# A change to a kernel

A Trainium2 kernel in raw Bass. Each change is traced through the code before it is run; then its result is given, and at the end why.

## The inputs

From the reference program:

~~~python
D_MODEL = 1024
BATCH = 1
SEQ = 1024
DEPTH = 1
GRID_W = 64
MEM_TOKENS = 256
MLSTM_HEADS = 4
MLSTM_QK_DIM = 64
MLSTM_V_DIM = 128
MLSTM_CHUNK = 64
MLSTM_CONV = 5
NA_HEADS = 8
NA_HEAD_DIM = 32
NA_WIN_ROWS = 8
NA_WIN_COLS = 16
MEM_HEADS = 4
MEM_HEAD_DIM = 64
N_BRANCH = 3
D_FF = 4 * D_MODEL
EPS = 1e-6
MLSTM_QK_W = MLSTM_HEADS * MLSTM_QK_DIM
MLSTM_V_W = MLSTM_HEADS * MLSTM_V_DIM
NA_W = NA_HEADS * NA_HEAD_DIM
MEM_W = MEM_HEADS * MEM_HEAD_DIM
IN_SPLITS = (2 * MLSTM_QK_W, MLSTM_V_W, MLSTM_V_W, 2 * MLSTM_HEADS, 2 * MLSTM_HEADS,
             3 * NA_W, MEM_W, N_BRANCH * D_MODEL)
D_IN = sum(IN_SPLITS)
A_DK = 128
A_DV = 128
A_HEADS = D_MODEL // (2 * A_DV)
CONV_K = 4
B_DK = 128
B_DV = 128
B_HEADS = D_MODEL // (2 * B_DV)
ROPE_BASE = 10000.0
CHUNK = 64
N_GROUPS = 8
EXPERTS_PER_GROUP = 8
N_EXPERTS = N_GROUPS * EXPERTS_PER_GROUP
TOP_K = 2
D_EXPERT = 256
A_QK = A_HEADS * A_DK
A_V = A_HEADS * A_DV
A_CONV = 2 * A_QK + A_V
B_QK = B_HEADS * B_DK
def setup_inputs(seed=0):
    out = dict(first_inputs(seed))
    for name, value in second_inputs(seed + 1).items():
        if name != "x":
            out[name + "_2"] = value
    return out
def setup_inputs(seed=0):
    import zlib
    import numpy as np
    out = dict(_drawn_inputs(seed))
    spreads = {}
    factors = {'conv_b': 4.02,
     'b_igate': 8.0,
     'g_na_q': 4.163,
     'g_na_k': 4.412,
     'rpb': 4.382,
     'g_mem': 4.277,
     'g_mem_q': 4.787,
     'g_mem_k': 6.107,
     'attn_norm_2': 3.197,
     'norm_a_2': 6.521,
     'norm_b_2': 8.0,
     'ffn_norm_2': 4.17,
     'final_norm_2': 2.868}
    for name, (base, spread) in spreads.items():
        noise = np.random.default_rng([zlib.crc32(name.encode()), seed]).standard_normal(out[name].shape)
        drawn = base * np.exp(spread * noise) if base else spread * noise
        out[name] = jnp.asarray(drawn.astype(out[name].dtype))
    for name, factor in factors.items():
        out[name] = (out[name] * factor).astype(out[name].dtype)
    return out
~~~

## The kernel

This version passes the check below. Parts that the changes do not touch are left out, as marked.

~~~python
import itertools
import math
from contextlib import ExitStack
import numpy as np
import concourse.bass as bass
from concourse import mybir
ALU = mybir.AluOpType
ACT = mybir.ActivationFunctionType
AX = mybir.AxisListType
F32 = mybir.dt.float32
I32 = mybir.dt.int32
U32 = mybir.dt.uint32
F32R = mybir.dt.float32r
P = 128
BANK = 512
D = 1024
S = 1024
KT = D // P
TT = S // P
# ... lines 20 to 22 left out
M_HEADS, M_QK, M_V, M_CONV = 4, 64, 128, 5
NA_HEADS, NA_HD, GRID_W, WIN_R, WIN_C = 8, 32, 64, 8, 16
MEM_HEADS, MEM_HD = 4, 64
A_HEADS, A_CONV_K = 4, 4
# ... lines 27 to 30 left out
class Steps:
    def __init__(self, nc, ctx, name):
        self.sem = ctx.enter_context(nc.semaphore(name))
        self.count = 0
    def done(self, ins):
        ins.then_inc(self.sem, 1)
        self.count += 1
        return ins
    def settle(self, eng):
        eng.wait_ge(self.sem, self.count)
    def then_wait(self, eng, ins):
        self.done(ins)
        self.settle(eng)
class Chip:
    def __init__(self, nc, ctx, io):
        self.nc, self.io, self.ctx = nc, io, ctx
        self.psum = ctx.enter_context(nc.psum_tensor("banks", [P, 8, BANK], F32))
        self.raw = ctx.enter_context(nc.sbuf_tensor("raw_weights", [P, KT, HALF], F32))
# ... lines 49 to 57 left out
    def bank(self, i, n=BANK, parts=P):
        return self.psum[0:parts, i, 0:n]
    def sb(self, mem, name, shape, dt=F32):
        return mem.enter_context(self.nc.sbuf_tensor(name, shape, dt))
# ... lines 62 to 66 left out
    def sem(self, mem, name):
        return mem.enter_context(self.nc.semaphore(name))
# ... lines 69 to 77 left out
    def parts(self, j):
        return [self.split_ring[:, j % RING, i, :, :] for i in range(2)]
    def wide_parts(self, j):
        return [wide(p) for p in self.parts(j)]
    def split_chunk(self, dve, j):
        if j >= len(self.chunks):
            return
        upper, lower = self.parts(j)
        dve.wait_ge(self.raw_landed, 16 * (j + 1))
        if j >= RING:
            dve.wait_ge(self.used, j - RING + 1)
        take_upper(self.nc.vector, upper, self.raw[:, :, :]).then_inc(self.upper_done, 1)
        dve.wait_ge(self.upper_done, j + 1)
        take_lower(self.nc.vector, lower, self.raw[:, :, :], upper).then_inc(self.split_done, 1)
    def wait_split(self, pe, j):
        pe.wait_ge(self.split_done, j + 1)
# ... lines 94 to 107 left out
C_FFN = C_OUT + 4
C_IN2 = C_FFN + 32
# ... lines 110 to 153 left out
def first_norm(c, name, tiles, n_split, hT, needed, others, w_if):
    nc, n, upper = c.nc, len(tiles), hT[0]
    XS, XN, NB, SOON = 3, 2, 4, 4
    with ExitStack() as mem:
# ... lines 158 to 163 left out
        ss = c.sb(mem, name + "_ss", [P, n])
# ... lines 165 to 171 left out
        copied = c.sem(mem, name + "_copied")
# ... lines 173 to 175 left out
        V = Steps(nc, mem, name + "_dve_steps")
# ... lines 177 to 281 left out
class TileNorm:
# ... lines 283 to 285 left out
        self.ss, self.ms, self.rstd = (c.sb(mem, name + n, [P, TT]) for n in ("_ss", "_ms", "_rstd"))
# ... lines 287 to 295 left out
        self.copied = c.sem(mem, name + "_copied")
# ... lines 297 to 314 left out
    def scale(self, dve, i, x):
# ... lines 316 to 319 left out
    def turn(self, pe, i):
        pe.wait_ge(self.normed, i + 1)
        for g in range(2):
            b = 2 * i + g
            if b >= 4:
                pe.wait_ge(self.copied, b - 3)
            for k in range(4):
                last = self.c.nc.tensor.transpose(self.c.bank(b % 4)[:, k * P:(k + 1) * P],
                                                  self.row(i)[:, (4 * g + k) * P:(4 * g + k + 1) * P], self.c.k["ident"][:, :])
            last.then_inc(self.transposed, 1)
# ... lines 330 to 345 left out
        last = pe.matmul(out, acts[:, k, m * P:(m + 1) * P], w[:, k, :], start=(k == 0), stop=(k == kt - 1))
# ... lines 347 to 349 left out
        last = pe.matmul(out, w[:, k, c0:c0 + P], acts[:, k, t0:t0 + nt], start=(k == 0), stop=(k == kt - 1))
    return last
PASSES = ((0, 0), (0, 1), (1, 0))
def split_tokens(pe, bank, acts, pair, w, kt=KT):
    for a in range(2):
        m = 2 * pair + a
        for k in range(kt):
            for x, y in PASSES:
                last = pe.matmul(bank[:, a * HALF:(a + 1) * HALF], acts[x][:, k, m * P:(m + 1) * P].bitcast(F32R),
                                 w[y][:, k, :].bitcast(F32R), start=(k == 0 and x == y), stop=(k == kt - 1 and x == 1))
    return last
# ... lines 361 to 373 left out
def mlstm_inputs(c, hT, w_if, whole, qk_raw, qkT, v_sb, og, row, dec_row, m_dram, w_dram, stored):
    nc = c.nc
    PAD = M_CONV // 2
    with ExitStack() as mem:
        whole_back = c.sem(mem, "in1_whole_back")
        product = c.sem(mem, "in1_product")
        copied = c.sem(mem, "in1_copied")
# ... lines 381 to 392 left out
        I, X, T1, DCUM, A, M, W, WS = range(8)
        QK = [(2 * half + a, th) for half in range(2) for th in range(2) for a in range(2)]
# ... lines 395 to 399 left out
        def _(pe):
# ... lines 401 to 403 left out
            for i in range(EARLY_QK, 8):
                ch, th = QK[i]
# ... lines 406 to 423 left out
        def _(act):
            for i in range(24):
# ... lines 426 to 451 left out
                if i < 8:
                    ch, th = QK[i]
# ... lines 454 to 460 left out
        def _(dve):
# ... lines 462 to 501 left out
            for ch in range(4):
                if ch == 2:
                    c.split_chunk(dve, C_O)
                for i in range(M_CONV):
# ... lines 506 to 508 left out
                    else:
                        ins = nc.vector.scalar_tensor_tensor(qkT[:, ch, :], src, c.k["conv1"][:, ch, i:i + 1],
# ... lines 511 to 523 left out
def mlstm(c, qk_raw, qkT, v_sb, og, row, work, dec_row, m_dram, w_dram, stored, m_ring):
# ... lines 525 to 529 left out
    with ExitStack() as mem:
# ... lines 531 to 543 left out
        ss, ms, rstd = (part(TT, M_HEADS) for _ in range(3))
# ... lines 545 to 576 left out
        I, X, T1, DCUM, A, M, W, WS = range(8)
# ... lines 578 to 634 left out
                        last = nc.tensor.transpose(c.bank(6 + p % 2)[:, (2 * a + i) * P:(2 * a + i + 1) * P], qkT[:, 2 + i, chunk(j)], c.k["ident"][:, :])
# ... lines 636 to 640 left out
                    last = nc.tensor.transpose(c.bank(m - DONE)[:, h * P:(h + 1) * P], h_of(t, h), c.k["ident"][:, :])
# ... lines 642 to 644 left out
                    nc.tensor.transpose(c.bank(4)[:, which * 64 + m * 8:which * 64 + m * 8 + 8], row(r)[:, chunk(m)], c.k["ident"][0:8, 0:8])
# ... lines 646 to 691 left out
        def _(act):
            act.wait_ge(cols_ready, 2)
            def exps(n):
# ... lines 695 to 698 left out
                for h in range(M_HEADS):
                    last = nc.scalar.activation(weights[:, n % 4, place(h), :], m_ring[:, n % 4, h * P:(h + 1) * P], ACT.Exp,
                                                bias=a_col[:, j, 4 * d + h:4 * d + h + 1], scale=-1.0)
# ... lines 702 to 758 left out
        def _(dve):
# ... lines 760 to 809 left out
            def gate(m):
# ... lines 811 to 834 left out
def attention_inputs(c, whole, hT, memT, naT, v_na, qmT, kmT, v_mem):
# ... lines 836 to 842 left out
    NB, NR, NS, G = 6, 4, 3, 512 // NA_HD
    with ExitStack() as mem:
        raw = c.sb(mem, "at_raw", [P, NR, BANK])
        sq = c.sb(mem, "at_squares", [P, NS, BANK])
        ss = c.sb(mem, "at_ss", [P, n, G])
# ... lines 848 to 851 left out
        V = Steps(nc, mem, "at_dve_steps")
# ... lines 853 to 856 left out
        product = c.sem(mem, "at_product")
# ... lines 858 to 869 left out
        def _(pe):
            def turn(i):
                w = units[i][2]
                pe.wait_ge(normed, i + 1)
                if i >= 2:
                    pe.wait_ge(turned_copied, i - 1)
                for k in range(w // P):
                    last = nc.tensor.transpose(c.bank(NB + i % 2)[:, k * P:(k + 1) * P],
                                               raw[:, i % NR, k * P:(k + 1) * P], c.k["ident"][:, :])
                last.then_inc(turned, 1)
# ... lines 880 to 937 left out
        def _(dve):
# ... lines 939 to 956 left out
            for i, (j, m, w, hd, *_) in enumerate(units):
# ... lines 958 to 966 left out
                for lo, hi, q in ((0, 256, j != C_MEMKV), (256, 512, False)):
                    if lo < w:
                        v = raw[:, i % NR, lo:hi].rearrange("p (g d) -> p g d", d=hd)
                        r = rstd[:, i, lo // hd:hi // hd].unsqueeze(2).to_broadcast([P, 256 // hd, hd])
                        ins = nc.vector.scalar_tensor_tensor(v, v, hd ** -0.5 if q else 1.0, r, ALU.mult, ALU.mult)
# ... lines 972 to 982 left out
def attention(c, naT, v_na, qmT, kmT, v_mem, hnT, hcT, tables):
# ... lines 984 to 989 left out
    NS, NP, NT, MK = 3, 6, 2, MEM // P
# ... lines 991 to 996 left out
    with ExitStack() as mem:
# ... lines 998 to 1013 left out
        copied = c.sem(mem, "at_p_copied")
# ... lines 1015 to 1034 left out
        def _(pe):
# ... lines 1036 to 1054 left out
            def turn(u):
                pe.wait_ge(normed, u + 1)
                for i in range(banks_before[u], banks_before[u + 1]):
                    if i >= NT:
                        pe.wait_ge(copied, i - NT + 1)
                    for k in range(4):
                        if units[u][0] == "mem":
                            p = sc[:, u % NS, k // MK, k % MK * P:(k % MK + 1) * P]
                        else:
                            p = sc[:, u % NS, i - banks_before[u], k * P:(k + 1) * P]
                        last = nc.tensor.transpose(c.bank(4 + i % NT)[:, k * P:(k + 1) * P], p, c.k["ident"][:, :])
                    last.then_inc(turned, 1)
# ... lines 1067 to 1174 left out
def gated_branches(c, hT, branches, lowers, yT):
# ... lines 1176 to 1178 left out
    NB = 4
    with ExitStack() as mem:
# ... lines 1181 to 1186 left out
        gate = c.sb(mem, "br_gate", [P, 3, BANK])
# ... lines 1188 to 1283 left out
def project_norm(c, name, acts, j0, x_sb, residual, gain, whole=None, hT=None, keep=None, logits=None):
    nc = c.nc
    LAG = 3
    with ExitStack() as mem:
# ... lines 1288 to 1290 left out
        product = c.sem(mem, name + "_product")
        added = c.sem(mem, name + "_added")
        x_there = c.sem(mem, name + "_x_there")
        V = Steps(nc, mem, name + "_dve_steps")
# ... lines 1295 to 1427 left out
def ffn(c, hT, x_sb, uT, scratch, gain, x_rows):
    nc = c.nc
    LAG = 3
    with ExitStack() as mem:
        r = c.sb(mem, "ff_relu", [P, 2, BANK])
        norm = TileNorm(c, mem, "ff", scratch[:, 0:TileNorm.SLOTS, :], scratch[:, TileNorm.SLOTS, :])
        product = c.sem(mem, "ff_product")
# ... lines 1435 to 1438 left out
        V = Steps(nc, mem, "ff_dve_steps")
# ... lines 1440 to 1453 left out
        def _(pe):
            for f in range(QUARTERS):
                for i in range(16):
# ... lines 1457 to 1463 left out
                    split_channels(nc.tensor, c.bank(i % 8), hT, (i % 2) * BANK, BANK, c.parts(j), (i // 2 % 2) * P).then_inc(product, 1)
                for n in range(2):
                    for h in range(2):
# ... lines 1467 to 1470 left out
                        for m in range(TT):
# ... lines 1472 to 1476 left out
                            if h:
                                last.then_inc(product, 1)
# ... lines 1479 to 1485 left out
            for i in range(TT - LAG, TT):
                norm.turn(pe, i)
        @block.scalar
        def _(act):
            for f in range(QUARTERS):
                for i in range(16):
                    u = 16 * f + i
                    act.wait_ge(product, 32 * f + i + 1)
# ... lines 1494 to 1508 left out
        def _(dve):
            for f in range(QUARTERS):
                for i in range(16):
# ... lines 1512 to 1515 left out
                    if i == 0 and f:
                        dve.wait_ge(product, 32 * f)
                    V.then_wait(dve, nc.vector.tensor_tensor(square, square, square, ALU.mult))
                    split(dve, nc.vector, V, square, upper, lower).then_inc(squared, 1)
                    if i % 4 == 1:
                        c.split_chunk(dve, C_FFN + 8 * f + i // 4 + 1)
                for n in range(2):
                    last_pass = f == QUARTERS - 1 and n == 1
                    c.split_chunk(dve, C_FFN + 8 * f + 5 + 2 * n)
                    if last_pass:
                        c.split_chunk(dve, C_IN2)
                    for m in range(TT + LAG + 1 if last_pass else TT):
                        u = 16 * f + 8 * n + m
                        if m < TT:
                            dve.wait_ge(product, 32 * f + 16 + 8 * n + m + 1)
# ... lines 1531 to 1535 left out
                            nc.vector.tensor_tensor(x, x, c.bank(m), ALU.add).then_inc(added, 1)
                        if last_pass:
                            if m >= LAG + 1:
                                norm.lowers(dve, m - LAG - 1, hT[0], hT[1])
                            if 1 <= m <= TT:
# ... lines 1541 to 1547 stand in the diff
    with ExitStack() as mem:
        raw = c.sb(mem, "di_raw", [P, 2, PAD + S])
        cv = [conv[:, 2 * i:2 * i + 2, :] for i in range(2)]
        zeroed = c.sem(mem, "di_zeroed")
        wba_split = c.sem(mem, "di_beta_alpha_weights_split")
        w_ba = [c.sb(mem, "di_w_ba_" + n, [P, KT, 8])[:, :, :] for n in ("upper", "lower")]
        small_T = c.sb(mem, "di_beta_alpha_rows", [8, S])
        product = c.sem(mem, "di_product")
        copied = c.sem(mem, "di_copied")
        tap = Steps(nc, mem, "di_taps")
        conv_done = c.sem(mem, "di_conv_done")
        silu_done = c.sem(mem, "di_silu_done")
        turned = c.sem(mem, "di_turned")
# ... lines 1561 to 1568 stand in the diff
            c.load_chunks(sp, C_IN2 + 9)
        @block.tensor
        def _(pe):
            def turn(ch):
                pe.wait_ge(silu_done, ch + 1)
                for g in range(2):
                    b = 2 * ch + g
                    if b >= 4:
                        pe.wait_ge(turned_copied, b - 3)
                    for k in range(4):
                        last = nc.tensor.transpose(c.bank(NB + b % 4)[:, k * P:(k + 1) * P],
                                                   cv[ch % 2][:, g, k * P:(k + 1) * P], c.k["ident"][:, :])
                    last.then_inc(turned, 1)
            g = 0
            for ch in range(NCH):
                if ch % 2 == 0:
                    c.wait_split(pe, C_IN2 + ch // 2)
                for th in range(2):
                    if g >= NB:
                        pe.wait_ge(copied, g - NB + 1)
                    split_channels(nc.tensor, c.bank(g % NB), hT, th * BANK, BANK, c.parts(C_IN2 + ch // 2), ch % 2 * P).then_inc(product, 1)
# ... lines 1590 to 1603 stand in the diff
                for k in range(KT):
                    for x, y in PASSES:
                        last = nc.tensor.matmul(c.bank(g % NB, parts=8), w_ba[x][:, k, :].bitcast(F32R),
                                                hT[y][:, k, th * BANK:(th + 1) * BANK].bitcast(F32R),
# ... lines 1608 to 1617 stand in the diff
            def squares(ch):
                for g in range(2):
                    b = 2 * ch + g
                    act.wait_ge(turned_copied, b + 1)
                    for k in range(4):
                        if 4 * b + k:
                            act.wait_ge(squared, 4 * b + k)
                        nc.scalar.activation(junk[:, :], qkv[:, 4 * g + k, ch * P:(ch + 1) * P], ACT.Square,
                                             accum_out=ss[:, 4 * g + k, ch:ch + 1]).then_inc(squared, 1)
# ... lines 1627 to 1629 left out
            for ch in range(NCH):
                for th in range(2):
                    g = 2 * ch + th
                    act.wait_ge(product, g + 1)
                    if g % 4 == 3:
                        act.sem_inc(c.used, 1)
                    if ch >= 2 and th == 0:
                        act.wait_ge(conv_done, ch - 1)
                    nc.scalar.activation(raw[:, ch % 2, PAD + th * BANK:PAD + (th + 1) * BANK], c.bank(g % NB), ACT.Copy).then_inc(copied, 1)
                    if ch and th == 0:
                        silu(ch - 1)
# ... lines 1641 to 1660 stand in the diff
            def copy(ch):
                for g in range(2):
                    b = 2 * ch + g
                    dve.wait_ge(turned, b + 1)
                    nc.vector.tensor_copy(qkv[:, 4 * g:4 * g + 4, ch * P:(ch + 1) * P],
                                          c.bank(NB + b % 4).rearrange("p (a b) -> p a b", a=4)).then_inc(turned_copied, 1)
            for ch in range(NCH):
                if ch % 2 == 0:
                    c.split_chunk(dve, C_IN2 + ch // 2 + 1)
                if ch == 0:
                    wait_consts(c, dve)
                    split(dve, nc.vector, tap, c.k["w_ba"][:, :, :], w_ba[0], w_ba[1]).then_inc(wba_split, 1)
                dve.wait_ge(copied, 2 * ch + 2)
# ... lines 1674 to 1676 left out
                for i in range(A_CONV_K):
# ... lines 1678 to 1681 left out
                    else:
                        ins = nc.vector.scalar_tensor_tensor(dst, src, w, dst, ALU.mult, ALU.add)
                    if i < A_CONV_K - 1:
                        tap.then_wait(dve, ins)
                ins.then_inc(conv_done, 1)
# ... lines 1687 to 1696 stand in the diff
    return ap.rearrange("p (h d) -> p h d", d=G_DIM)
def per_head(col):
    return col.unsqueeze(2).to_broadcast([P, 4, G_DIM])
def same_for_heads(ap):
    return ap.unsqueeze(1).to_broadcast([P, 4, G_DIM])
def head(ap, h):
    return ap[:, h * G_DIM:(h + 1) * G_DIM]
LEVELS = 6
HB = 64
# ... lines 1706 to 1712 stand in the diff
        def tile(name):
            return c.sb(mem, "dr_" + name, [P, BANK])[:, :]
        kT, qT, kbT, vnew, state, qdT_1 = (tile(n) for n in ("kT", "qT", "kbT", "vnew", "state", "qdT"))
        kb, kbg, qd, gmask = (c.raw[:, 2 * i:2 * i + 2, :].rearrange("p a b -> p (a b)") for i in range(4))
        decT, attnT_0, attnT_1, wTn_0, wTn_1, kdec_0, kdec_1, qdT_0 = (scratch[:, i, :] for i in range(8))
        attnT, wTn, kdec, qdT = (attnT_0, attnT_1), (wTn_0, wTn_1), (kdec_0, kdec_1), (qdT_0, qdT_1)
        M = ring[:, 0:LEVELS * 256].rearrange("p (l n) -> p l n", l=LEVELS)
        AT, F_0, F_1 = (ring[:, 1536 + i * BANK:1536 + (i + 1) * BANK] for i in range(3))
        T, U, X = (ring[:, 3072 + i * 256:3072 + (i + 1) * 256] for i in range(3))
# ... lines 1722 to 1740 stand in the diff
        s = {n: c.sem(mem, "dr_" + n) for n in names}
        block = mem.enter_context(nc.Block())
        def group(ap, gr):
            return ap[:, gr * 2 * HB:(gr + 1) * 2 * HB]
# ... lines 1745 to 1753 left out
        def _(pe):
            def front(m):
                pe.wait_ge(s["gmask"], m + 1)
                if m >= 2:
                    pe.wait_ge(s["state"], m)
                nc.tensor.matmul(c.bank(2), c.k["mask_gt"][:, :], gmask, start=True, stop=True).then_inc(s["decay_sum"], 1)
                k, q = qkv[:, m, BANK:2 * BANK], qkv[:, m, 0:BANK]
# ... lines 1761 to 1763 left out
                for i, (src, ready) in enumerate(((k, "kn"), (kb, "kb"), (q, "qn"), (qd, "qd"))):
# ... lines 1765 to 1767 left out
                    for h in range(H):
                        last = nc.tensor.transpose(head(c.bank(i % 2), h), head(src, h), c.k["ident"][:, :])
                    last.then_inc(s["turned"], 1)
                pe.wait_ge(s["turned_copied"], 4 * m + 2)
                pe.wait_ge(s["dec_exp"], m + 1)
# ... lines 1773 to 1784 left out
            def first_transposes(m):
                for gr in range(GROUPS):
# ... lines 1787 to 1789 left out
                    for h in (2 * gr, 2 * gr + 1):
                        for b in range(2):
                            last = nc.tensor.matmul(blk(c.bank(4 + gr), h % 2, b), blk(U, h, b),
                                                    c.k["ident"][b * HB:(b + 1) * HB, b * HB:(b + 1) * HB], start=True, stop=True,
# ... lines 1794 to 1837 left out
            def new_values(m):
                pe.wait_ge(s["wT"], m + 1)
                pe.wait_ge(s["vb"], m + 1)
# ... lines 1841 to 1843 left out
                vb = qkv[:, m, 2 * BANK:3 * BANK]
                for h in range(H):
                    nc.tensor.matmul(head(c.bank(0), h), head(F[m % 2], h), head(vb, h), start=True, stop=False)
                    last = nc.tensor.matmul(head(c.bank(0), h), head(wTn[m % 2], h), head(state, h), start=False, stop=True)
                last.then_inc(s["v_there"], 1)
            def out_and_state(m):
# ... lines 1850 to 1854 left out
                    nc.tensor.matmul(head(c.bank(1), h), head(qdT[m % 2], h), head(state, h), start=True, stop=False)
                    last = nc.tensor.matmul(head(c.bank(1), h), head(attnT[m % 2], h), head(vnew, h), start=False, stop=True)
                last.then_inc(s["o_there"], 1)
                pe.wait_ge(s["kdec"], m + 1)
# ... lines 1859 to 1865 stand in the diff
            last.then_inc(s["g_sums"], 1)
            pe.wait_ge(s["eg"], 1)
            for m in range(C):
                front(m)
# ... lines 1870 to 1878 left out
                w_rows(m)
            new_values(C - 1)
            out_and_state(C - 1)
        @block.vector
# ... lines 1883 to 1896 stand in the diff
                return ap.rearrange("p (h d) -> p h d", h=2)
            def front(m):
                if m:
                    dve.wait_ge(s["decay_sum"], m)
                nc.vector.tensor_tensor(heads(gmask), same_for_heads(c.k["mask_le"][:, :]), per_head(g[:, m, :]), ALU.mult).then_inc(s["gmask"], 1)
                dve.wait_ge(s["kn"], m + 1)
                if m:
                    dve.wait_ge(s["turned"], 4 * m)
                nc.vector.tensor_tensor(heads(kb), heads(qkv[:, m, BANK:2 * BANK]), per_head(beta[:, m, :]), ALU.mult).then_inc(s["kb"], 1)
                dve.wait_ge(s["qn"], m + 1)
                nc.vector.tensor_tensor(heads(qd), heads(qkv[:, m, 0:BANK]), per_head(eg[:, 0, m, :]), ALU.mult).then_inc(s["qd"], 1)
# ... lines 1908 to 1910 left out
                nc.vector.tensor_tensor(heads(kbg), heads(kb), per_head(eg[:, 0, m, :]), ALU.mult).then_inc(s["kbg"], 1)
# ... lines 1912 to 1915 left out
                V.done(nc.vector.tensor_tensor(AT[0:HB, :], c.psum[0:HB, 2, :], decT[0:HB, :], ALU.mult))
                nc.vector.tensor_tensor(heads(AT)[HB:P, :, 0:HB], c.psum[HB:P, 2, :].rearrange("p (h d) -> p h d", d=G_DIM)[:, :, 0:HB],
                                        heads(decT)[HB:P, :, HB:P], ALU.mult).then_inc(s["AT"], 1)
                for gr in range(GROUPS):
# ... lines 1920 to 1922 left out
                    nc.vector.tensor_tensor(two(group(U, gr)), c.k["ident_blocks"][:, :].unsqueeze(1).to_broadcast([P, 2, HB]),
# ... lines 1924 to 1931 left out
            def update(m, level):
                for gr in range(GROUPS):
# ... lines 1934 to 1942 left out
                    for b in range(2):
                        rows = slice(b * HB, (b + 1) * HB)
                        ins = nc.vector.tensor_tensor(heads(F[m % 2])[rows, 2 * gr:2 * gr + 2, rows], two(group(U, gr))[rows, :, :],
# ... lines 1946 to 1948 left out
                        else:
                            V.done(ins)
# ... lines 1951 to 1955 left out
            def new_state(m):
                dve.wait_ge(s["s_there"], m + 1)
                for h in range(H):
                    ins = nc.vector.scalar_tensor_tensor(head(state, h), head(state, h), eg[:, 2, m, h:h + 1], head(c.bank(2), h),
                                                         ALU.mult, ALU.add)
                ins.then_inc(s["state"], 1)
            def finish(m):
                dve.wait_ge(s["ors"], m + 1)
                for h in range(H):
                    ins = nc.vector.scalar_tensor_tensor(head(o[:, m, :], h), head(c.bank(1), h), ors[:, m, h:h + 1], head(o[:, m, :], h),
# ... lines 1966 to 1976 left out
                for level in range(4, LEVELS):
                    update(m, level)
                corner(m)
            new_state(C - 1)
# ... lines 1981 to 1991 stand in the diff
                act.wait_ge(s["decay_sum"], m + 1)
                if m:
                    act.wait_ge(s["attnT"], m)
                nc.scalar.activation(decT, c.bank(2), ACT.Exp).then_inc(s["dec_exp"], 1)
                for i, dst in enumerate((kT, kbT, qT, qdT[m % 2])):
# ... lines 1997 to 2001 left out
                    nc.scalar.activation(dst, c.bank(i % 2), ACT.Copy).then_inc(s["turned_copied"], 1)
            def vnew_copy(m):
# ... lines 2004 to 2006 left out
                nc.scalar.activation(vnew, c.bank(0), ACT.Copy).then_inc(s["vnew"], 1)
            def x_copy(m, level):
                for gr in range(GROUPS):
                    act.wait_ge(s["X_there"], n_x(m, level, gr))
                    if level < LEVELS:
                        nc.scalar.activation(group(X, gr), c.bank(4 + gr)[:, 0:2 * HB], ACT.Copy).then_inc(s["X"], 1)
                    else:
                        nc.scalar.activation(group(X, gr)[HB:P, :], c.bank(4 + gr)[HB:P, 0:2 * HB], ACT.Copy).then_inc(s["X"], 1)
# ... lines 2015 to 2020 left out
            for m in range(C):
# ... lines 2022 to 2033 left out
                nc.scalar.activation(wTn[m % 2], c.bank(3), ACT.Copy, scale=-1.0).then_inc(s["wT"], 1)
# ... lines 2035 to 2037 left out
        def _(pl):
            G.then_wait(pl, nc.gpsimd.memset(half[:, :], -0.5))
            def normed_keys_queries(m):
                q, k = (qkv[:, m, i * BANK:(i + 1) * BANK] for i in range(2))
                G.then_wait(pl, nc.gpsimd.tensor_scalar(rs[:, m, :], ss[:, m, :], EPS, None, ALU.add))
                G.then_wait(pl, nc.gpsimd.tensor_tensor(rs[:, m, :], rs[:, m, :], half[:, :].to_broadcast([P, 8]), ALU.pow))
                G.then_wait(pl, nc.gpsimd.tensor_scalar(rs[:, m, 0:4], rs[:, m, 0:4], G_DIM ** -0.5, None, ALU.mult))
                nc.gpsimd.tensor_tensor(heads(k), heads(k), per_head(rs[:, m, 4:8]), ALU.mult).then_inc(s["kn"], 1)
                nc.gpsimd.tensor_tensor(heads(q), heads(q), per_head(rs[:, m, 0:4]), ALU.mult).then_inc(s["qn"], 1)
            def roots(m):
                pl.wait_ge(s["o_squared"], 4 * m + 4)
# ... lines 2049 to 2055 stand in the diff
                pl.wait_ge(s["dec_exp"], m + 1)
                nc.gpsimd.tensor_tensor(heads(decT), heads(decT), same_for_heads(c.k["mask_le"][:, :]), ALU.mult).then_inc(s["decT"], 1)
                pl.wait_ge(s["AT"], m + 1)
                for level in range(LEVELS):
                    nc.gpsimd.tensor_tensor(compact(M[:, level, :]), heads(AT)[:, :, 0:HB],
                                            c.k["level_masks"][:, level, :].unsqueeze(1).to_broadcast([P, H, HB]), ALU.mult).then_inc(s["M"], 1)
# ... lines 2062 to 2065 left out
                pl.wait_ge(s["kn"], m + 1)
                nc.gpsimd.tensor_tensor(heads(kdec[m % 2]), heads(k), per_head(eg[:, 1, m, :]), ALU.mult).then_inc(s["kdec"], 1)
                nc.gpsimd.tensor_tensor(heads(v), heads(v), per_head(beta[:, m, :]), ALU.mult).then_inc(s["vb"], 1)
# ... lines 2069 to 2071 left out
def retention_inputs(c, hT, q, k, v, gate, tables):
    nc = c.nc
    cos, sin = tables
    with ExitStack() as mem:
        tmp = c.sb(mem, "ri_tmp", [P, 2, BANK])
        tables_there = c.sem(mem, "ri_tables_there")
        product = c.sem(mem, "ri_product")
        taken = c.sem(mem, "ri_taken")
        turned = c.sem(mem, "ri_rotated")
        V = Steps(nc, mem, "ri_dve_steps")
        block = mem.enter_context(nc.Block())
        FIRST = C_IN2 + 8
# ... lines 2084 to 2089 left out
        def _(pe):
            for n in range(4):
                for r in range(2):
                    j = FIRST + 2 * n + r
                    c.wait_split(pe, j)
                    for m in range(TT):
# ... lines 2096 to 2098 left out
                        if r:
                            last.then_inc(product, 1)
# ... lines 2101 to 2103 left out
        def _(dve):
# ... lines 2105 to 2107 left out
            for n in range(4):
                c.split_chunk(dve, FIRST + 2 * n + 1)
                for m in range(TT):
# ... lines 2111 to 2114 left out
                    else:
                        dve.wait_ge(product, i + 1)
# ... lines 2117 to 2120 left out
                        else:
# ... lines 2122 to 2125 left out
                            for x in range(2):
                                ins = nc.vector.tensor_tensor(heads_of(part)[:, :, x * 64:(x + 1) * 64], halves[:, :, x, :],
# ... lines 2128 to 2139 left out
        def _(act):
            for m in range(TT):
                i = 3 * TT + m
                act.wait_ge(product, i + 1)
                if m == TT - 1:
                    act.sem_inc(c.used, 1)
                nc.scalar.activation(gate[:, m, :], c.bank(m), ACT.Silu).then_inc(taken, 1)
def retention_decay(h):
    return 1.0 - 2.0 ** (-5.0 - h)
def retention(c, q, k, v, o, first, upper, lower):
    nc = c.nc
    H, C = A_HEADS, TT
    with ExitStack() as mem:
# ... lines 2153 to 2162 left out
        G = Steps(nc, mem, "rt_pool_steps")
# ... lines 2164 to 2198 left out
                        last = nc.tensor.transpose(head(c.bank(i), h), head(src[:, m, :], h), c.k["ident"][:, :])
# ... lines 2200 to 2204 left out
                    last = nc.tensor.transpose(head(c.bank(3), h), head(first[:, m, :], h), c.k["ident"][:, :])
# ... lines 2206 to 2211 left out
                    last = nc.tensor.transpose(head(c.bank(7), h), head(o[:, m, :], h), c.k["ident"][:, :])
# ... lines 2213 to 2265 left out
        def _(dve):
# ... lines 2267 to 2269 left out
            def finish(m):
                dve.wait_ge(s["ors"], m + 1)
                for h in range(H):
                    ins = nc.vector.scalar_tensor_tensor(head(o[:, m, :], h), head(c.bank(4 + m % 2), h), ors[:, m, h:h + 1],
# ... lines 2274 to 2281 left out
            for m in range(C):
# ... lines 2283 to 2291 left out
                for h in range(H):
                    ins = nc.vector.scalar_tensor_tensor(head(state, h), head(state, h), retention_decay(h) ** P,
# ... lines 2294 to 2327 left out
        self.gate, self.up, self.down = [], [], []
# ... lines 2329 to 2346 left out
def route(c, lg, experts, weights, of_token, to_pick):
    nc = c.nc
    with ExitStack() as mem:
# ... lines 2350 to 2361 left out
        M = t("M", TT, E)
# ... lines 2363 to 2376 left out
        V = Steps(nc, mem, "ro_dve_steps")
# ... lines 2378 to 2437 left out
            nc.tensor.matmul(c.bank(6)[0:1, E:E + P], ovexp[:, :], c.k["ident"][:, :], start=True, stop=True).then_inc(ovrow_there, 1)
# ... lines 2439 to 2551 left out
def run_experts(c, experts, h_rows, y_rows, of_token, to_pick):
# ... lines 2553 to 2556 left out
    with ExitStack() as mem:
# ... lines 2558 to 2563 left out
        hT = c.sb(mem, "ex_hT", [P, HT, P])
# ... lines 2565 to 2587 left out
        TAIL = halves(LAST)
# ... lines 2589 to 2664 left out
        def _(pe):
            def turn(u, q, n):
                if not isinstance(u, int) or u:
                    pe.wait_ge(xT_ready, u * 2)
                pe.wait_ge(x_there[q], n * 16 + 16)
                pe.sem_inc(passed_pe, 1)
                for k in range(KT):
                    last = nc.tensor.transpose(c.bank(k // 4)[:, k % 4 * P:(k % 4 + 1) * P], xg[:, q, k * P:(k + 1) * P], c.k["ident"][:, :])
                last.then_inc(turned, 1)
# ... lines 2674 to 2690 left out
                    last = nc.tensor.transpose(c.bank(3)[:, f * P:(f + 1) * P], h[:, f * P:(f + 1) * P], c.k["ident"][:, :])
# ... lines 2692 to 2723 left out
            with pe.Fori(0, n_last(pe)) as i:
                u = i + LAST
                parts = [(s, i + n, cols) for s, n, cols in TAIL]
# ... lines 2727 to 2784 left out
def combine(c, x_sb, y_rows, weights, out):
    nc = c.nc
    with ExitStack() as mem:
        g = c.sb(mem, "co_rows", [P, TT, 2, D])
        junk = c.sb(mem, "co_squares", [P, 2, D])
        ss = c.sb(mem, "co_ss", [P, TT])
        rstd = c.sb(mem, "co_rstd", [P, TT])
        half = c.sb(mem, "co_half", [P, 1])
        G = Steps(nc, mem, "co_pool_steps")
# ... lines 2794 to 2849 left out
def build(nc, io, out):
    with ExitStack() as ctx:
# ... lines 2852 to 2861 left out
        upper_0, hT, lower, hT_2 = c.same_place(ctx, ("hT_upper_0", "hT", "hT_lower", "hT_2"), [P, KT, S])
        work = ctx.enter_context(ExitStack())
        ring, dr_ring, c.split_ring = c.same_place(work, ("na_bias_tables", "dr_scratch", "split_weights"), [P, RING, 2, KT, HALF])
        with ExitStack() as b1:
# ... lines 2866 to 2900 left out
            h_parts = [c.sb(work, "hT_upper", [P, KT, S])[:, :, :], lower]
            with ExitStack() as at:
# ... lines 2903 to 2908 left out
                attention_inputs(c, hT, h_parts, memT, naT, v_na, qmT, kmT, v_mem)
                ring = ring.rearrange("p r i k n -> p (r i k n)")
                tables = [ring[:, i * NA_TABLE:(i + 1) * NA_TABLE] for i in range(5)]
                attention(c, naT, v_na, qmT, kmT, v_mem, hnT, hcT, tables)
            with ExitStack() as br:
                yT = c.sb(br, "yT", [P, KT, S])[:, :, :]
                flat_lower = x_lower.rearrange("p t n -> p (t n)").rearrange("p (k n) -> p k n", n=S)
                gated_branches(c, h_parts, [(hmT, io["w_proj_mlstm"]), (hnT, io["w_proj_na"]), (hcT, io["w_proj_mem"])],
                               [flat_lower[:, 0:4, :], flat_lower[:, 4:6, :], flat_lower[:, 6:8, :]], yT)
                project_norm(c, "out1", h_parts, C_OUT, x_sb, x_rows, io["k_g_ffn_row"], whole=yT)
        x2_dram = nc.dram_tensor("x2_rows", (S, D), F32, kind="Internal").ap()
        with ExitStack() as ff:
            scratch, u_upper = c.same_place(ff, ("ff_scratch", "uT_upper"), [P, KT, S])
            u_lower = c.sb(ff, "uT_lower", [P, KT, S])[:, :, :]
            ffn(c, h_parts, x_sb, [u_upper, u_lower], scratch, io["k_attn_norm_row"], x2_dram)
        recycle_semaphores(c)
        second = ctx.enter_context(ExitStack())
        place_later(c, second, [
            ("level_masks", [P, LEVELS, HB]), ("ident_blocks", [P, HB]), ("w_ba", [P, KT, 8]), ("conv2", [P, 12, A_CONV_K]),
            ("norm_a", [P, P]), ("norm_b", [P, BANK]), ("a_log", [P, 4]), ("dt_bias", [P, 4]), ("q_decay", [P, 4]),
            ("k_decay", [P, 4])])
        y_rows = nc.dram_tensor("y_rows", (2 * S, D), F32, kind="Internal").ap()
        o_a, o_b = x_sb[:, :, 0:BANK], x_sb[:, :, BANK:D]
        with ExitStack() as dr:
# ... lines 2933 to 2940 stand in the diff
                tables = c.sb(tb, "t_cos", [P, TT, P]), c.sb(tb, "t_sin", [P, TT, P])
                retention_inputs(c, h_parts, q, k, v, o_b, tables)
            retention(c, q, k, v, o_b, o_a, h_parts[0], h_parts[1])
        h_rows = nc.dram_tensor("h_rows", (S, D), F32, kind="Internal").ap()
# ... lines 2945 to 2950 left out
        project_norm(c, "out2", h_parts, C_OUT2, x_sb, x2_dram, io["k_ffn_norm_row"], hT=hT_2, keep=h_rows, logits=logits)
# ... lines 2952 to 3015 left out
    return np.ascontiguousarray(np.repeat(g, P, axis=0))
# ... lines 3017 to 3079 left out
~~~

## The check

Each version is built for the chip and then run in the instruction-level simulator with its race detector on. The run must end, and the outputs must be finite and agree with the reference within bounds. A version can fail by a data race, a semaphore race, a deadlock, NaN or inf, wrong values, a read of memory that it has not written, or a refusal by the build. The simulator fills memory that was never written with NaN and refuses most reads of bytes that still belong to an earlier tile. The race detector takes semaphore waits and drains, with what follows from them, as order. Queue order serves between TensorE's matmuls and transposes, except in the row-tile case below; on another engine it does not order a compute instruction's write after an earlier compute instruction's read, whatever the distance. It also counts as data races, when nothing orders them, two engines on one PSUM bank and 32-partition quadrant, reads included; two matmuls from different row tiles of one tiling mode into one bank and quadrant; and two Pool instructions in which different Q7 cores both read or both write the same 16 partitions, the cores being counted from each operand's start partition. A wait on an engine's compute instruction covers its earlier compute instructions. Most reads of SBUF or PSUM bytes last written under another tensor's name are refused, padding included.

## Change 1, to the kernel above

~~~diff
--- before.py
+++ after.py
@@ -1541,7 +1541,7 @@
                                 norm.scale(dve, m - 1, x_sb[:, m - 1, :])
                         elif m == 1:
                             c.split_chunk(dve, C_FFN + 8 * f + 6 + 2 * n)
-def delta_inputs(c, hT, qkv, gate, small, ss, conv):
+def delta_inputs(c, hT, qkv, gate, small, ss, conv, beta, g_log, ea):
     nc = c.nc
     PAD = A_CONV_K - 1
     NCH = 12
@@ -1561,8 +1561,15 @@
         turned_copied = c.sem(mem, "di_turned_copied")
         squared = c.sem(mem, "di_squared")
         junk = c.sb(mem, "di_junk", [P, G_DIM])
+        t1, t2 = (c.sb(mem, "di_" + n, [P, TT, A_HEADS])[:, :, :] for n in ("t1", "t2"))
+        abs_ready = c.sem(mem, "di_abs_ready")
+        ea_ready = c.sem(mem, "di_ea_ready")
+        exp_ready = c.sem(mem, "di_exp_ready")
+        log_ready = c.sem(mem, "di_log_ready")
         block = mem.enter_context(nc.Block())
         NB = 4
+        SMALL_ROWS = 2 * NCH + 2
+        SMALL = SMALL_ROWS + 2
         @block.sync
         def _(sp):
             load_awaited(c, sp)
@@ -1590,14 +1597,7 @@
                     g += 1
                 if ch:
                     turn(ch - 1)
-            for m in range(TT):
-                pe.wait_ge(copied, g - NB + 1)
-                if m % 4 == 0:
-                    c.wait_split(pe, C_IN2 + 6 + m // 4)
-                split_tokens(nc.tensor, c.bank(g % NB), hT, m % 4, c.parts(C_IN2 + 6 + m // 4)).then_inc(product, 1)
-                g += 1
-                if m == 0:
-                    turn(NCH - 1)
+            turn(NCH - 1)
             pe.wait_ge(wba_split, 1)
             for th in range(2):
                 pe.wait_ge(copied, g - NB + 1)
@@ -1608,10 +1608,18 @@
                                                 start=(k == 0 and x == y), stop=(k == KT - 1 and x == 1))
                 last.then_inc(product, 1)
                 g += 1
-            pe.wait_ge(copied, g)
             for m in range(TT):
-                last = nc.tensor.transpose(c.bank(g % NB)[:, m * 8:(m + 1) * 8], small_T[:, m * P:(m + 1) * P], c.k["ident"][0:8, 0:8])
-            last.then_inc(product, 1)
+                if m == 1:
+                    pe.wait_ge(copied, SMALL_ROWS)
+                    for t in range(TT):
+                        last = nc.tensor.transpose(c.bank(g % NB)[:, t * 8:(t + 1) * 8], small_T[:, t * P:(t + 1) * P], c.k["ident"][0:8, 0:8])
+                    last.then_inc(product, 1)
+                    g += 1
+                pe.wait_ge(copied, g - NB + 1)
+                if m % 4 == 0:
+                    c.wait_split(pe, C_IN2 + 6 + m // 4)
+                split_tokens(nc.tensor, c.bank(g % NB), hT, m % 4, c.parts(C_IN2 + 6 + m // 4)).then_inc(product, 1)
+                g += 1
         @block.scalar
         def _(act):
             act.wait_ge(zeroed, 1)
@@ -1641,20 +1649,30 @@
                 if 2 <= ch < 10:
                     squares(ch - 2)
             silu(NCH - 1)
+            g = 2 * NCH
+            for th in range(2):
+                act.wait_ge(product, g + 1)
+                nc.scalar.activation(small_T[:, th * BANK:(th + 1) * BANK], c.bank(g % NB, parts=8), ACT.Copy).then_inc(copied, 1)
+                g += 1
             for m in range(TT):
-                g = 2 * NCH + m
+                if m == 1:
+                    act.wait_ge(product, g + 1)
+                    nc.scalar.activation(small[:, :, :], c.bank(g % NB)[:, 0:8 * TT].rearrange("p (t n) -> p t n", n=8), ACT.Copy).then_inc(copied, 1)
+                    g += 1
+                    act.wait_ge(copied, SMALL)
+                    nc.scalar.activation(beta[:, :, :], small[:, :, 0:A_HEADS], ACT.Sigmoid)
+                    nc.scalar.activation(ea[:, :], c.k["a_log"][:, :], ACT.Exp).then_inc(ea_ready, 1)
+                if m == 2:
+                    act.wait_ge(abs_ready, 1)
+                    nc.scalar.activation(t2, t2, ACT.Exp, scale=-1.0).then_inc(exp_ready, 1)
+                    act.wait_ge(exp_ready, 1)
+                    nc.scalar.activation(t2, t2, ACT.Ln, bias=1.0).then_inc(log_ready, 1)
                 act.wait_ge(product, g + 1)
                 if m % 4 == 3:
                     act.sem_inc(c.used, 1)
                 nc.scalar.activation(gate[:, m % 4 * 2:m % 4 * 2 + 2, m // 4 * HALF:(m // 4 + 1) * HALF],
                                      c.bank(g % NB).rearrange("p (t n) -> p t n", t=2), ACT.Silu).then_inc(copied, 1)
-            g = 2 * NCH + TT
-            for th in range(2):
-                act.wait_ge(product, g + 1)
-                nc.scalar.activation(small_T[:, th * BANK:(th + 1) * BANK], c.bank(g % NB, parts=8), ACT.Copy).then_inc(copied, 1)
                 g += 1
-            act.wait_ge(product, g + 1)
-            nc.scalar.activation(small[:, :, :], c.bank(g % NB)[:, 0:8 * TT].rearrange("p (t n) -> p t n", n=8), ACT.Copy).then_inc(copied, 1)
         @block.vector
         def _(dve):
             nc.vector.memset(raw[:, :, 0:PAD], 0.0).then_inc(zeroed, 1)
@@ -1687,10 +1705,19 @@
                 if ch:
                     copy(ch - 1)
             copy(NCH - 1)
-            for n in range(2):
-                c.split_chunk(dve, C_IN2 + 7 + n)
+            c.split_chunk(dve, C_IN2 + 7)
+            dve.wait_ge(copied, SMALL)
+            tap.then_wait(dve, nc.vector.tensor_tensor(t1, small[:, :, A_HEADS:2 * A_HEADS],
+                                                       c.k["dt_bias"][:, :].unsqueeze(1).to_broadcast([P, TT, A_HEADS]), ALU.add))
+            nc.vector.scalar_tensor_tensor(t2, t1, -1.0, t1, ALU.mult, ALU.max).then_inc(abs_ready, 1)
+            dve.wait_ge(log_ready, 1)
+            dve.wait_ge(ea_ready, 1)
+            tap.then_wait(dve, nc.vector.scalar_tensor_tensor(t1, t1, 0.0, t2, ALU.max, ALU.add))
+            nc.vector.scalar_tensor_tensor(g_log[:, :, :], t1, -1.0, ea[:, :].unsqueeze(1).to_broadcast([P, TT, A_HEADS]),
+                                           ALU.mult, ALU.mult)
+            c.split_chunk(dve, C_IN2 + 8)
             for m in range(TT):
-                dve.wait_ge(copied, 2 * NCH + 4 + m // 2 + 1)
+                dve.wait_ge(copied, SMALL + 4 + m // 2)
                 v = gate[:, m, :].rearrange("p (h d) -> p h d", d=P)
                 nc.vector.tensor_tensor(v, v, c.k["norm_a"][:, :].unsqueeze(1).to_broadcast([P, 4, P]), ALU.mult)
 def heads(ap):
@@ -1706,7 +1733,7 @@
 GROUPS = 2
 def compact(ap):
     return ap.rearrange("p (h d) -> p h d", d=HB)
-def delta_rule(c, qkv, o, small, ss, scratch, ring):
+def delta_rule(c, qkv, o, ss, scratch, ring, beta, g):
     nc = c.nc
     H, C = A_HEADS, TT
     with ExitStack() as mem:
@@ -1722,19 +1749,13 @@
         F = (F_0, F_1)
         rs = c.sb(mem, "dr_rs", [P, C, 8])
         half = c.sb(mem, "dr_half", [P, 1])
-        beta = c.sb(mem, "dr_beta", [P, C, H])
-        g = c.sb(mem, "dr_g", [P, C, H])
-        t1 = c.sb(mem, "dr_t1", [P, C, H])
-        t2 = c.sb(mem, "dr_t2", [P, C, H])
-        ea = c.sb(mem, "dr_ea", [P, H])
         eg = c.sb(mem, "dr_eg", [P, 3, C, H])
         oss = c.sb(mem, "dr_oss", [P, C, H])
         ors = c.sb(mem, "dr_ors", [P, C, H])
         junk = c.sb(mem, "dr_junk", [P, G_DIM])
         V = Steps(nc, mem, "dr_dve_steps")
-        A = Steps(nc, mem, "dr_act_steps")
         G = Steps(nc, mem, "dr_pool_steps")
-        names = ["alpha", "abs", "log", "g", "g_sums", "eg", "kn", "qn", "kdec", "vb", "gmask", "decay_sum", "dec_exp",
+        names = ["g_sums", "eg", "kn", "qn", "kdec", "vb", "gmask", "decay_sum", "dec_exp",
                  "decT", "kb", "kbg", "qd", "turned", "turned_copied", "A_there", "attn_there", "AT", "attnT", "M", "U",
                  "T_there", "T", "X_there", "X", "XU_there", "F_diagonal", "F_zero", "F", "w_there", "wT", "v_there", "vnew", "o_there",
                  "o_squared", "ors", "s_there", "state", "o_done"]
@@ -1859,7 +1880,6 @@
                 for h in range(H):
                     last = nc.tensor.matmul(head(c.bank(2), h), head(kdec[m % 2], h), head(vnew, h), start=True, stop=True)
                 last.then_inc(s["s_there"], 1)
-            pe.wait_ge(s["g"], 1)
             for i, mask in enumerate((c.k["mask_le"], c.k["mask_gt"], c.k["ones"])):
                 last = nc.tensor.matmul(c.bank(7)[:, i * C * H:(i + 1) * C * H], mask[:, :],
                                         g[:, :, :].rearrange("p c h -> p (c h)"), start=True, stop=True)
@@ -1883,14 +1903,6 @@
         def _(dve):
             nc.vector.memset(state, 0.0).then_inc(s["state"], 1)
             nc.vector.memset(ring[:, 2048:3072], 0.0).then_inc(s["F_zero"], 1)
-            x = small[:, :, H:2 * H]
-            V.then_wait(dve, nc.vector.tensor_tensor(t1[:, :, :], x, c.k["dt_bias"][:, :].unsqueeze(1).to_broadcast([P, C, H]), ALU.add))
-            nc.vector.scalar_tensor_tensor(t2[:, :, :], t1[:, :, :], -1.0, t1[:, :, :], ALU.mult, ALU.max).then_inc(s["abs"], 1)
-            dve.wait_ge(s["log"], 1)
-            V.then_wait(dve, nc.vector.scalar_tensor_tensor(t1[:, :, :], t1[:, :, :], 0.0, t2[:, :, :], ALU.max, ALU.add))
-            nc.vector.scalar_tensor_tensor(g[:, :, :], t1[:, :, :], -1.0, ea[:, :].unsqueeze(1).to_broadcast([P, C, H]),
-                                           ALU.mult, ALU.mult).then_inc(s["g"], 1)
-            dve.wait_ge(s["g"], 1)
             dve.wait_ge(s["F_zero"], 1)
             dve.wait_ge(s["eg"], 1)
             def two(ap):
@@ -1981,11 +1993,6 @@
             finish(C - 1)
         @block.scalar
         def _(act):
-            nc.scalar.activation(beta[:, :, :], small[:, :, 0:H], ACT.Sigmoid).then_inc(s["alpha"], 1)
-            A.done(nc.scalar.activation(ea[:, :], c.k["a_log"][:, :], ACT.Exp))
-            act.wait_ge(s["abs"], 1)
-            A.then_wait(act, nc.scalar.activation(t2[:, :, :], t2[:, :, :], ACT.Exp, scale=-1.0))
-            nc.scalar.activation(t2[:, :, :], t2[:, :, :], ACT.Ln, bias=1.0).then_inc(s["log"], 1)
             act.wait_ge(s["g_sums"], 1)
             nc.scalar.activation(eg[:, :, :, :].rearrange("p a c h -> p (a c h)"), c.bank(7)[:, 0:3 * C * H], ACT.Exp).then_inc(s["eg"], 1)
             def front(m):
@@ -2049,7 +2056,6 @@
                 G.then_wait(pl, nc.gpsimd.tensor_scalar(ors[:, m, :], oss[:, m, :], 1.0 / G_DIM, EPS, ALU.mult, ALU.add))
                 nc.gpsimd.tensor_tensor(ors[:, m, :], ors[:, m, :], half[:, :].to_broadcast([P, H]), ALU.pow).then_inc(s["ors"], 1)
             normed_keys_queries(0)
-            pl.wait_ge(s["alpha"], 1)
             pl.wait_ge(s["eg"], 1)
             for m in range(C):
                 k, v = (qkv[:, m, i * BANK:(i + 1) * BANK] for i in (1, 2))
@@ -2933,8 +2939,10 @@
             qkv = c.sb(dr, "qkv_a", [P, TT, 3 * BANK])
             small = c.sb(dr, "beta_alpha", [P, TT, 8])
             ss = c.sb(dr, "dr_ss", [P, TT, 8])
-            delta_inputs(c, h_parts, qkv, o_a, small, ss, o_b)
-            delta_rule(c, qkv, o_a, small, ss, o_b, dr_ring[:, 1, :, :, :].rearrange("p i k n -> p (i k n)"))
+            beta, g = (c.sb(dr, "dr_" + n, [P, TT, A_HEADS]) for n in ("beta", "g"))
+            ea = c.sb(dr, "dr_ea", [P, A_HEADS])
+            delta_inputs(c, h_parts, qkv, o_a, small, ss, o_b, beta, g, ea)
+            delta_rule(c, qkv, o_a, ss, o_b, dr_ring[:, 1, :, :, :].rearrange("p i k n -> p (i k n)"), beta, g)
         with ExitStack() as rt:
             q, k, v = (c.sb(rt, "rt_" + n, [P, TT, BANK]) for n in "qkv")
             with ExitStack() as tb:
~~~

### Trace

1. Hunks in order.
- `delta_inputs` gains `beta, g_log, ea`.
- It adds tiles `t1, t2`, four semaphores, `SMALL_ROWS = 26` and `SMALL = 28`.
- PE: `turn(NCH - 1)` comes first, then the two small products. The gate loop follows, with the `small_T` transposes at `m == 1`.
- ACT: `small_T` copies come first, then the gate loop with the `small` copy, Sigmoid, Exp, Exp and Ln inside.
- DVE: the softplus arithmetic sits between splits `C_IN2+7` and `C_IN2+8`, and the gate wait has a new count.
- `delta_rule` loses `small`, five tiles, `A`, the semaphores alpha/abs/log/g, and their waits on PE, ACT, DVE and Pool.
- The caller allocates `dr_beta`, `dr_g` and `dr_ea` in `dr`.

2. PE numbering. The conv loop runs 12 × 2 products, so g ends at 24. The small products take g=24 (bank 0) and g=25 (bank 1). Gate m=0 takes g=26 (bank 2). At m=1 the transposes take g=27 (bank 3), and gate m=1 takes g=28 (bank 0). Gate m=7 is g=34 (bank 2). So gate m≥1 has g=27+m, 35 products in all.

3. ACT numbering. `g = 2 * NCH` starts at 24 and the two copies give copied 25 and 26. Gate m=0 waits product 27 and gives copied 27. At m=1 it waits product 28, copies bank 3 into `small`, and gives copied 28. Gate m=1 waits product 29. The last gate has g=34, product 35, copied 35. Both engines agree on every bank and count.

4. Is a bank overwritten before ACT has read it?
- g=24 waits copied 21, g=25 waits 22, and g=26 waits 23 (the copy of g=22, bank 2).
- The transposes have no `g - NB + 1` wait. They need 24 for bank 3, and `pe.wait_ge(copied, SMALL_ROWS)` demands 26.
- g=28 waits 25, the copy of g=24. g=30 waits 27. g=31 waits 28, the `small` copy out of bank 3.
- g=34 waits 31, the copy of g=30 in bank 2.

No PE write meets an ACT read in one bank. The turns use banks 4 to 7, guarded by `turned_copied`.

5. Does the transpose read complete `small_T`? Its two halves are written by the copies numbered 25 and 26, and the wait is 26. All increments of `copied` come from ACT, a strict FIFO per the Trainium skill's PSUM page, so the count names those two copies.

6. Moving `turn(NCH - 1)` ahead: can PE block? It waits silu_done 12. ACT's `silu(NCH - 1)` precedes its wait for product 25, and the conv it depends on needs only products already issued. b=22 and 23 wait turned_copied 19 and 20, which DVE reaches in `copy(10)` within ch=11. DVE's `copy(11)` then waits for turned 24 and gets it. No loop forms.

7. Weight ring. The value of `RING` is left out, but `dr_ring[:, 1, ...]` makes it at least 2; the tightest case is 2.
- Split `C_IN2+7` needs `used` to cover chunk `C_IN2+5`. ACT's `g % 4 == 3` increment at g=23 supplies that.
- Split `C_IN2+8` needs chunk `C_IN2+6`, released by ACT at gate m=3. Before m=3 ACT passes m=2, which needs `abs_ready`.
- DVE issues the abs before it reaches split 8, and it needs only copied 28, at ACT's m=1.
- PE at m=4 needs split 7, which DVE does before the softplus.

The chain DVE split 7 → ACT m=1 → DVE abs → ACT Exp/Ln → DVE g_log and, separately, ACT m=3 → split 8 is acyclic.

8. Softplus operands, ordered one by one.
- t1 is written and settled by `tap.then_wait`, then read by the abs instruction, which writes t2 and increments `abs_ready`.
- ACT rewrites t2 by Exp, waits `exp_ready`, then rewrites it by Ln into `log_ready`. The wait covers the same-engine dependence.
- DVE then overwrites t1, which abs had read. Queue order would not cover write-after-read on DVE, but `dve.wait_ge(log_ready, 1)` follows from `abs_ready`, so abs has completed.
- The last op reads settled t1, and `ea` under `ea_ready`.
- `tap`'s count is kept by its own object, and DVE alone increments it in the printed lines.

9. Reads of `small`. Sigmoid is on ACT after ACT's own copy, with `act.wait_ge(copied, SMALL)` between. DVE reads columns 4 to 8 after the same value. The copy fills all [P, 8, 8] from the 64 columns that eight transposes write, so nothing unwritten is read.

10. Constants read earlier than before. DVE's `dt_bias` comes after its own `wait_consts(c, dve)` at ch=0. ACT's `a_log` has no direct wait. Is it ordered? DVE passes `wait_consts`, then does `wba_split`; PE waits `wba_split` before g=24; ACT has waited product 25 before touching `a_log`. That orders it if `wait_consts` covers all constants. Its body is left out, but both names stand in the same `place_later` list as `w_ba`, `conv2` and `norm_a`, which this block already needs.

11. Gate multiply on DVE. Row m needs pair m//2 in both halves; the later half is gate iteration 4 + m//2. By step 3 its copied value is 28 + 4 + m//2, i.e. 32 for rows 0 and 1, 35 for rows 6 and 7. `SMALL + 4 + m // 2` gives exactly 32 and 35. The maximum, 35, is reached.

12. Removed waits in `delta_rule`. PE's wait on `g`, Pool's on `alpha` and DVE's on `g` guarded writes now in the earlier Block. The last writes of beta and g_log carry no increment; PE reads `g` with no wait, so the Block end must order g_log. That boundary already carries cross-engine data: Pool's first `normed_keys_queries(0)` reads ss and qkv, written by ACT and DVE in `delta_inputs`, with no wait printed before it. Sigmoid also precedes ACT's later Ln and `log_ready`, and g_log precedes split 8. Only unseen lines could still name the removed `A`, `t1` or `small`; none printed does.

13. Space and legality. The printed `delta_inputs` tiles come to 8216 + 512 + 4096 + 512 = 13336 bytes, plus t1, t2 256 and beta, g, ea 272, about 13864. The former `delta_rule` held 12288 of tiles plus about 1940 of small ones, about 14228, on the same base. The new high point stays below what fitted. Operands are fp32 SBUF at partition 0. The new tiles start unwritten but are each written in full first: t1 and t2 by DVE, beta and ea by ACT, g by DVE.

14. Values. max(t1, 0) + ln(1 + exp(-|t1|)), times -exp(a_log), is the same formula as the deleted lines, and Sigmoid still reads columns 0 to 4. `mask_le` matmuls read `g` in the same [P, 8, 4] shape.

15. Weighing. No bank, count or dependence comes out short. The riskiest new access is the transposes' write into bank 3 without the usual wait, closed by `pe.wait_ge(copied, SMALL_ROWS)`. Behind it stands the unincremented beta and g_log crossing the Block boundary, and ACT's indirect constant wait. The forecast is a pass, with small doubt over left-out lines.

Verdict before the run: it passes the check (chance of passing: 90 in 100).

### Result

The version passed the check. It also gave the right result on a Trainium2 chip.

## Why change 1 passed

A near version deadlocked:

~~~text
DeadlockException: Deadlock detected!
simulate(): machine quiescent with 49 timeline(s) still parked — deadlock:
  core 0 I-14319: parked on SemWait { wait: SyncWait { sync_type: semaphore, id: 234, ant_name: Some("di_copied"), wait_mode: sem_ge_imm, wait_value: Some(30), wait_reg: None }, receive_overhead_ns: 29 }
  core 0 I-143
~~~

From that version to this one:

~~~diff
--- before.py
+++ after.py
@@ -1706,17 +1706,16 @@
                     copy(ch - 1)
             copy(NCH - 1)
-            for n in range(2):
-                c.split_chunk(dve, C_IN2 + 7 + n)
+            c.split_chunk(dve, C_IN2 + 7)
+            dve.wait_ge(copied, SMALL)
+            tap.then_wait(dve, nc.vector.tensor_tensor(t1, small[:, :, A_HEADS:2 * A_HEADS],
+                                                       c.k["dt_bias"][:, :].unsqueeze(1).to_broadcast([P, TT, A_HEADS]), ALU.add))
+            nc.vector.scalar_tensor_tensor(t2, t1, -1.0, t1, ALU.mult, ALU.max).then_inc(abs_ready, 1)
+            dve.wait_ge(log_ready, 1)
+            dve.wait_ge(ea_ready, 1)
+            tap.then_wait(dve, nc.vector.scalar_tensor_tensor(t1, t1, 0.0, t2, ALU.max, ALU.add))
+            nc.vector.scalar_tensor_tensor(g_log[:, :, :], t1, -1.0, ea[:, :].unsqueeze(1).to_broadcast([P, TT, A_HEADS]),
+                                           ALU.mult, ALU.mult)
+            c.split_chunk(dve, C_IN2 + 8)
             for m in range(TT):
-                if m == 0:
-                    dve.wait_ge(copied, SMALL)
-                    tap.then_wait(dve, nc.vector.tensor_tensor(t1, small[:, :, A_HEADS:2 * A_HEADS],
-                                                               c.k["dt_bias"][:, :].unsqueeze(1).to_broadcast([P, TT, A_HEADS]), ALU.add))
-                    nc.vector.scalar_tensor_tensor(t2, t1, -1.0, t1, ALU.mult, ALU.max).then_inc(abs_ready, 1)
-                    dve.wait_ge(log_ready, 1)
-                    dve.wait_ge(ea_ready, 1)
-                    tap.then_wait(dve, nc.vector.scalar_tensor_tensor(t1, t1, 0.0, t2, ALU.max, ALU.add))
-                    nc.vector.scalar_tensor_tensor(g_log[:, :, :], t1, -1.0, ea[:, :].unsqueeze(1).to_broadcast([P, TT, A_HEADS]),
-                                                   ALU.mult, ALU.mult)
                 dve.wait_ge(copied, SMALL + 4 + m // 2)
                 v = gate[:, m, :].rearrange("p (h d) -> p h d", d=P)
~~~

The order could most easily have broken on DVE around the last weight split. ACT releases chunk `C_IN2 + 6` through `act.sem_inc(c.used, 1)` at gate m=3, but before m=2 it stops at `act.wait_ge(abs_ready, 1)`. DVE must therefore issue the abs instruction before `c.split_chunk(dve, C_IN2 + 8)`, whose `dve.wait_ge(self.used, j - RING + 1)` needs that release if RING is 2. RING's value is left out, but the deadlock fits 2; with 3, chunk `C_IN2 + 5`, released at g=23, would have sufficed.

The near version ran both splits first, then the softplus. DVE waited for `used`, ACT for `abs_ready`, and neither could move.

The message fits: ACT had finished gate m=1, so `copied` stood at 29. PE went on to g=33 (gate m=6), whose `pe.wait_ge(copied, g - NB + 1)` asks for 30, the printed value. The DVE and ACT parks are likely, as the message is cut off.

Here split 7, which PE needs at m=4, stays ahead, and split 8 follows the softplus. The rule comes from the code: a ring slot is refilled only after its release, so nothing that leads to that release may stand behind the refill.

The trace in hindsight. Step 7 decided it: it found the chain from abs to the release at m=3 and placed split 8 after it, taking RING as 2.

Step 6 is false at "which DVE reaches in `copy(10)` within ch=11": turned_copied 19 and 20 come from `copy(9)`, within ch=10.

Step 7's "DVE split 7 → ACT m=1" is false: ACT's m=1 needs gate products from chunk `C_IN2 + 6`; PE first needs split 7 at m=4. Neither slip alters the outcome.

Step 15 named bank 3 as riskiest; the near run shows split 8's place was a real one.

Steps 10 and 12 rested on the left-out `wait_consts` body and the Block boundary. The pass settles both for the simulator, and the chip run gave right values.

To carry over. When work that another engine waits for is moved among ring refills on an in-order queue, check that the release each refill needs does not depend on an instruction queued behind that refill.
